# A change to a kernel

A Trainium2 kernel in raw Bass. Each change is traced through the code before it is run; then its result is given, and at the end why.

## The inputs

From the reference program:

~~~python
D_MODEL = 1024
BATCH = 1
SEQ = 1024
DEPTH = 1
DEC_BATCH = 1
DEC_SEQ = 64
PAST_LEN = 512
CHUNK = 64
Q_BLOCK = 128
D_LRU = 1024
N_LRU_HEADS = 8
LRU_HEAD = D_LRU // N_LRU_HEADS
CONV_W = 4
LRU_C = 8.0
N_HEADS = 8
N_KV_HEADS = 2
HEAD_DIM = 128
GROUP = N_HEADS // N_KV_HEADS
D_ATT = N_HEADS * HEAD_DIM
KV_DIM = N_KV_HEADS * HEAD_DIM
N_IDX_HEADS = 8
IDX_DIM = 64
TOPK_MAX = 256
D_MIX = D_LRU + D_ATT
IN_SPLITS = (D_LRU, D_LRU, D_ATT, KV_DIM, KV_DIM, D_ATT, N_IDX_HEADS * IDX_DIM, IDX_DIM, N_IDX_HEADS)
IN_OFFSETS = (1024, 2048, 3072, 3328, 3584, 4608, 5120, 5184)
D_IN = 5192
EPS = 1e-6
kernel_name = "hybrid_rglru_dsa_stream_step"
_drawn_inputs = setup_inputs
def setup_inputs(seed: int = 0) -> dict:
    key = jax.random.key(seed)
    ks = jax.random.split(key, 24)
    f32 = jnp.float32
    nrm = lambda k, s, sc: jax.random.normal(k, s, f32) * sc
    u = jax.random.uniform(ks[20], (DEPTH, D_LRU), f32, 0.9, 0.999)
    p = u ** (1.0 / LRU_C)
    lru_lambda = jnp.log(p) - jnp.log1p(-p)
    return {
        "x_prompt": nrm(ks[0], (BATCH, SEQ, D_MODEL), 1.0),
        "x_sample": nrm(ks[1], (DEC_BATCH, DEC_SEQ, D_MODEL), 1.0),
        "c_prompt": nrm(ks[2], (BATCH, D_MODEL), 1.0),
        "c_sample": nrm(ks[3], (DEC_BATCH, D_MODEL), 1.0),
        "cache_k": nrm(ks[4], (DEPTH, DEC_BATCH, PAST_LEN, N_KV_HEADS, HEAD_DIM), 1.0),
        "cache_v": nrm(ks[5], (DEPTH, DEC_BATCH, PAST_LEN, N_KV_HEADS, HEAD_DIM), 1.0),
        "cache_idx_k": nrm(ks[6], (DEPTH, DEC_BATCH, PAST_LEN, IDX_DIM), 1.0),
        "state_lru_h": nrm(ks[7], (DEPTH, DEC_BATCH, D_LRU), 0.5),
        "state_conv": nrm(ks[8], (DEPTH, DEC_BATCH, CONV_W - 1, D_LRU), 1.0),
        "w_mod": nrm(ks[9], (DEPTH, D_MODEL, 3 * D_MODEL), 0.5 * D_MODEL ** -0.5),
        "b_mod": nrm(ks[10], (DEPTH, 3 * D_MODEL), 0.02),
        "g_norm": 1.0 + nrm(ks[11], (DEPTH, D_MODEL), 0.02),
        "w_in": nrm(ks[12], (DEPTH, D_MODEL, D_IN), D_MODEL ** -0.5),
        "conv_w": nrm(ks[13], (DEPTH, CONV_W, D_LRU), CONV_W ** -0.5),
        "conv_b": nrm(ks[14], (DEPTH, D_LRU), 0.02),
        "w_r": nrm(ks[15], (DEPTH, N_LRU_HEADS, LRU_HEAD, LRU_HEAD), LRU_HEAD ** -0.5),
        "b_r": nrm(ks[16], (DEPTH, N_LRU_HEADS, LRU_HEAD), 0.02),
        "w_i": nrm(ks[17], (DEPTH, N_LRU_HEADS, LRU_HEAD, LRU_HEAD), LRU_HEAD ** -0.5),
        "b_i": nrm(ks[18], (DEPTH, N_LRU_HEADS, LRU_HEAD), 0.02),
        "lru_lambda": lru_lambda,
        "g_a": 1.0 + nrm(ks[19], (DEPTH, D_LRU), 0.02),
        "g_b": 1.0 + nrm(ks[21], (DEPTH, D_ATT), 0.02),
        "w_out": nrm(ks[22], (DEPTH, D_MIX, D_MODEL), D_MIX ** -0.5),
        "g_final": 1.0 + nrm(ks[23], (D_MODEL,), 0.02),
    }
def setup_inputs(seed=0):
    import zlib
    import numpy as np
    out = dict(_drawn_inputs(seed))
    spreads = {}
    factors = {'g_norm': 2.771, 'b_r': 8.0, 'b_i': 7.042, 'g_a': 8.0, 'g_b': 8.0, 'g_final': 2.902}
    for name, (base, spread) in spreads.items():
        noise = np.random.default_rng([zlib.crc32(name.encode()), seed]).standard_normal(out[name].shape)
        drawn = base * np.exp(spread * noise) if base else spread * noise
        out[name] = __import__('jax').numpy.asarray(drawn.astype(out[name].dtype))
    for name, factor in factors.items():
        out[name] = (out[name] * factor).astype(out[name].dtype)
    return out
~~~

## The kernel

This version passes the check below. Parts that the changes do not touch are left out, as marked.

~~~python
import concourse.bass as bass
import concourse.mybir as mybir
import numpy as np
from concourse.alu_op_type import AluOpType as ALU
F32 = mybir.dt.float32
F32R = mybir.dt.float32r
BF16 = mybir.dt.bfloat16
U32 = mybir.dt.uint32
ACT = mybir.ActivationFunctionType
P = 128
D = 1024
KT = D // P
T_PROMPT = 1024
T_SAMPLE = 64
# ... lines 15 to 17 left out
CH = TP // NCH
CHUNK = 64
PAST = 512
NKEY = T_PROMPT + PAST + T_SAMPLE
NH, NKV, GROUP = 8, 2, 4
# ... lines 23 to 34 left out
J_IQ, J_Q, J_K, J_V, J_LRU, J_ZB, J_END = 1, 5, 13, 15, 17, 33, 41
# ... lines 36 to 64 left out
    return sum((i in POOL_TILES) == pool for i, _, _ in INDEX_UNITS[:u])
POOL_UNITS = sum(i in POOL_TILES for i, _, _ in INDEX_UNITS)
# ... lines 67 to 71 left out
PASSES = [(i, g) for i in (2, 8, 3, 4, 5, 6, 7, 1, 0) for g in range(NKV)]
SMALL_PASS = PASSES.index((1, 0))
def key_tiles(i):
    k0, n = keys_of(i)
    return [(k0 + P * t, min(P, n - P * t)) for t in range((n + P - 1) // P)]
OUT_ORDER = [(0, 0), (1, 0), (2, 0), (3, 0), (0, 1), (1, 1)]
for _t in range(4, NT):
# ... lines 79 to 90 stand in the diff
            steps.append(("fill", fills))
            fills += 1
            if fills % KT == 0:
                steps.append(("take", fills // KT - 1))
                steps.append(("prep", INSIDE + fills // KT - 1))
    for a, (i, g) in enumerate(PASSES):
        kts = len(key_tiles(i))
        row_at = max(0, kts - 2)
        more = a + 1 < len(PASSES)
        heads = [("head", u) for u in range(GROUP * (a + 1), GROUP * (a + 2))] if more else []
        at_once = -(-GROUP // max(1, kts - 2))
        for t in range(kts):
            last = t == kts - 1
            if last:
# ... lines 105 to 116 stand in the diff
            x += 1
            steps += heads[:at_once]
            heads = heads[at_once:]
            fill(FILL_AFTER.get(a, 0))
        if not more:
            fill(INSIDE * KT)
        steps.append(("out", a))
    return steps
TURNS = [(a, t) for a, (i, g) in enumerate(PASSES) for t in range(len(key_tiles(i)))]
TURN_BANK_USERS = [step for step in attention_order() if step[0] in ("turn", "row")]
def turn_bank(kind, n):
    return 4 + TURN_BANK_USERS.index((kind, n)) % 2
# ... lines 129 to 132 left out
MOD_CH = 2 * D // MOD_CHUNKS
DVE_CHUNKS = (3, 4)
PE_CHUNKS = tuple(m for m in range(MOD_CHUNKS) if m not in DVE_CHUNKS)
DVE_COLS = slice(MOD_CH * DVE_CHUNKS[0], MOD_CH * (DVE_CHUNKS[-1] + 1))
EARLY_TILES = (0, 1, 2, 3)
# ... lines 138 to 152 stand in the diff
    def sem(name):
        return nc.alloc_semaphore(name)
    base = (nc.sbuf_base + 31) // 32 * 32
    def at(name, shape, dt, off):
        return nc.alloc_sbuf_tensor_at(name, shape, dt, offset=off)
    def nbytes(shape, dt):
        n = 2 if dt == BF16 else 4
        for s in shape[1:]:
            n *= s
        return (n + 31) // 32 * 32
# ... lines 163 to 165 left out
        def take(self, name, shape, dt):
            t = at(name, shape, dt, self.end)
            self.end += nbytes(shape, dt)
            assert self.end <= nc.sbuf_usable_end, (name, self.end)
            return t
# ... lines 171 to 236 left out
    mult = z.take("mult", [P, TP], F32)
    hidden = z.take("hidden", [P, TP], F32)
    silu_z = z.take("silu_z", [P, TP], F32)
    y_a = z.take("y_a", [P, TP], F32)
    gw_raw = z.take("gw_raw", [P, 2, P], F32)
    gw_hi = z.take("gw_hi", [P, 2, P], F32R)
    gw_lo = z.take("gw_lo", [P, 2, P], F32R)
    kv_rows_at = z.end
    kv_rows = z.take("kv_rows", [P, 2, NT, P], F32)
    wg_raw = z.take("wg_raw", [P, KT, P], F32)
    tie_eq = at("tie_eq", [P, D], BF16, kv_rows_at)
    tie_rank = at("tie_rank", [P, D], F32, kv_rows_at + nbytes([P, D], BF16))
    zx = Zone(zone_x)
    k_hi = zx.take("k_hi", [P, NKV, NKEY], F32R)
    k_lo = zx.take("k_lo", [P, NKV, NKEY], F32R)
    v_hi = zx.take("v_hi", [P, 13, NKV * P], F32R)
    v_lo = zx.take("v_lo", [P, 13, NKV * P], F32R)
    zone_kv = zx.end
    z = Zone(zone_kv)
    k_raw = z.take("k_raw", [P, NKV, NKEY], F32)
    v_raw = at("v_raw", [P, 13, NKV * P], F32, zone_kv)
# ... lines 258 to 274 stand in the diff
    probs_c = at("probs_c", [P, 8, 2 * P], F32, zone_scores)
    probs_b = at("probs_b", [P, 4, D], F32, zone_wsplit)
    z = Zone(zone_h)
# ... lines 278 to 284 stand in the diff
    wob_raw = at("wob_raw", [P, KT, D], F32, z.end)
    wob_lo = z.take("wob_lo", [P, KT, D], F32R)
    gf_rows = z.take("gf_rows", [P, D], F32)
    z = Zone(zone_bias + nbytes([P, bias_at(2)], BF16))
    acc = [z.take("acc0", [P, D], F32), z.take("acc1", [P, D], F32), at("acc2", [P, D], F32, zone_pt)]
    x_res = at("x_res", [P, 2, D], F32, zone_w)
    y_fin = at("y_fin", [P, 2, D], F32, zone_s)
# ... lines 292 to 295 left out
    gate_rows = z.take("gate_rows", [P, 2, D], F32)
    y_raw = z.take("y_raw", [P, 2, KT, P], F32)
    ps = nc.alloc_psum_tensor("ps", [P, 8, 512], F32)
# ... lines 299 to 305 left out
    def f32(ap):
        return ap.bitcast(F32)
# ... lines 308 to 357 left out
    select = sem("select")
    staged = [sem(f"staged_out{i}") for i in range(2)]
    kv_t = sem("kv_t")
    kv_read = sem("kv_read")
    kv_out = [sem(f"kv_out{i}") for i in range(2)]
# ... lines 363 to 395 left out
    v_in = sem("v_in")
    v_hi_done = sem("v_hi_done")
    v_lo_done = sem("v_lo_done")
    bias_done = sem("bias_done")
    q_in = [sem(f"q_in{i}") for i in range(2)]
    q_hi_done = sem("q_hi_done")
    q_lo_done = sem("q_lo_done")
# ... lines 403 to 412 left out
    pt_lo_done = sem("pt_lo_done")
    mixed = sem("mixed")
    o_sq_done = sem("o_sq_done")
    yb_done = sem("yb_done")
# ... lines 417 to 439 left out
    def split3(k, w_part_hi, w_part_lo, x_hi, x_lo, out, first, last):
        nc.tensor.matmul(out, w_part_hi, x_hi, start=first, stop=False)
        nc.tensor.matmul(out, w_part_hi, x_lo, start=False, stop=False)
        return nc.tensor.matmul(out, w_part_lo, x_hi, start=False, stop=last)
    block = nc.Block()
    with block:
        @block.sync
        def _(sp):
            def load_w(j, col, width=P):
                if not isinstance(j, int) or j >= 2:
                    sp.wait_ge(w_lo_done, j - 1)
                slot = load_w.slot
# ... lines 452 to 458 left out
            def load_mod(m):
                cols = slice(MOD_CH * m, MOD_CH * (m + 1))
# ... lines 461 to 530 left out
            def load_gate_block(i):
                if not isinstance(i, int) or i > 0:
                    sp.wait_ge(gate_ready, i)
                sp.dma_start(wg_raw[:, :, :], w_mod[:, :, bass.ds(i * P + 2 * D, P)]).then_inc(wg_in, 16)
# ... lines 535 to 552 left out
            def store_zb(m):
                slot = (J_ZB + m) % 2
                sp.wait_ge(zb_scaled, m + 1)
                sp.dma_start(zb_s[m], stage[:, slot, :]).then_inc(staged[slot], 16)
# ... lines 557 to 561 left out
            def load_values():
# ... lines 563 to 566 left out
                sp.wait_ge(kv_out[0], 64)
                sp.wait_ge(kv_out[1], 64)
# ... lines 569 to 599 left out
            def load_q(p_):
                i, g = PASSES[p_]
                t0, rows_ = tile_at(i)
                if p_ == 0:
                    sp.wait_ge(k_lo_done, 1)
# ... lines 605 to 614 stand in the diff
                t0, rows_ = tile_at(i)
# ... lines 616 to 625 stand in the diff
                t0, rows_ = tile_at(t)
                if e >= 2:
# ... lines 628 to 640 stand in the diff
                    load_q(p_ + 2)
                if 0 <= p_ - WO_PASS < KT:
                    load_wo(p_ - WO_PASS + 2)
# ... lines 644 to 651 stand in the diff
                    load_y(1)
                if p_ == SMALL_PASS:
                    load_y(2)
                if p_ == SMALL_PASS + 1:
# ... lines 656 to 667 left out
            sp.wait_ge(mixed, len(TURNS))
            sp.wait_ge(q_lo_done, len(PASSES))
# ... lines 670 to 673 left out
            sp.wait_ge(yb_out, 16 * len(PASSES))
            load_y(4)
            sp.dma_start(gf_rows[:, :], a["g_final"].rearrange("(b d) -> b d", b=1).broadcast_to([P, D])).then_inc(gf_in, 16)
# ... lines 677 to 690 left out
            sp.wait_ge(kv_out[0], 64)
            sp.wait_ge(kv_out[1], 64)
# ... lines 693 to 696 left out
        def _(pool):
# ... lines 698 to 704 left out
            def split_w(j, slot, width=P):
                pool.wait_ge(w_hi_done, j + 1)
                pool.tensor_tensor(w_lo[:, slot, :, 0:width], w_raw[:, slot, :, 0:width],
                                   f32(w_hi[:, slot, :, 0:width]), ALU.subtract).then_inc(w_lo_done, 1)
            split_w(0, 0, 72)
            split_w(1, 1)
            for k in POOL_LOW:
                pool.wait_ge(h_hi_done, k + 1)
                pool.tensor_tensor(h_lo[:, k, :], x_t[:, k, :], f32(h_hi[:, k, :]), ALU.subtract).then_inc(h_lo_pool, 1)
# ... lines 714 to 740 left out
            def split_gates(i):
                pool.wait_ge(gw_hi_done, i + 1)
                pool.tensor_tensor(gw_lo[:, :, :], gw_raw[:, :, :], f32(gw_hi[:, :, :]), ALU.subtract).then_inc(gw_lo_done, 1)
            def split_conv(i):
                pool.wait_ge(conv_hi_done, i + 1)
                pool.tensor_tensor(conv_lo[:, :], conv[:, :], f32(conv_hi[:, :]), ALU.subtract).then_inc(conv_lo_done, 1)
# ... lines 747 to 767 left out
            def scale_zb(m):
                slot = (J_ZB + m) % 2
                pool.wait_ge(set_read, 3 * (S_ZB + m) + 3 if m else 3 * (S_ZB - 2) + 3)
                pool.tensor_tensor(stage[:, slot, :], stage[:, slot, :],
                                   vec[:, V_GB + m:V_GB + m + 1].broadcast_to([P, TP]), ALU.mult).then_inc(zb_scaled, 1)
            def split_q(p_):
                i, g = PASSES[p_]
# ... lines 775 to 781 stand in the diff
            split_w(J_ZB + 3, (J_ZB + 3) % 2)
            square_hidden(7)
            for m in range(1, KT):
# ... lines 785 to 787 left out
                if m == 3:
                    pool.wait_ge(v_hi_done, 2)
                    pool.tensor_tensor(v_lo[:, 0:12, :], v_raw[:, 0:12, :], f32(v_hi[:, 0:12, :]),
                                       ALU.subtract).then_inc(v_lo_done, 1)
                    pool.tensor_tensor(v_lo[0:T_SAMPLE, 12, :], v_raw[0:T_SAMPLE, 12, :],
                                       f32(v_hi[0:T_SAMPLE, 12, :]), ALU.subtract).then_inc(v_lo_done, 1)
                if m == 5:
                    pool.wait_ge(k_hi_done, 1)
                    pool.tensor_tensor(k_lo[:, 0, :], k_raw[:, 0, :], f32(k_hi[:, 0, :]), ALU.subtract).then_inc(k_lo_done, 1)
                if m == 6:
                    split_q(0)
            def split_y(e):
                rows_ = tile_at(OUT_ORDER[e][0])[1]
                pool.wait_ge(y_hi_done, e + 1)
                pool.tensor_tensor(y_lo[:, e % 2, :, 0:rows_], y_raw[:, e % 2, :, 0:rows_],
                                   f32(y_hi[:, e % 2, :, 0:rows_]), ALU.subtract).then_inc(y_lo_done, 1)
            pool.wait_ge(ssa_ready, 1)
            pool.memset(hsq[:, :], 0.0).then_inc(osum, 1)
            for kind, n in attention_order():
                if kind == "head":
# ... lines 808 to 811 left out
                    if n % GROUP == GROUP - 1 and 0 <= k < KT:
                        pool.wait_ge(wo_hi_done, k + 1)
                        pool.tensor_tensor(woa_lo[:, k, :], wo_raw[:, k % 2, :], f32(woa_hi[:, k, :]),
                                           ALU.subtract).then_inc(wo_lo_done, 1)
# ... lines 816 to 828 left out
        def _(act):
# ... lines 830 to 839 left out
            def root(n, rows_=P, cols=slice(0, NT)):
                act.wait_ge(rs_step, 6 * n + 1)
                nc.scalar.activation(norm_q[0:rows_, cols], norm_v[0:rows_, cols], ACT.Sqrt).then_inc(rs_sqrt, 1)
            def read_turned(i):
# ... lines 844 to 846 left out
                nc.scalar.activation(x_t[:, :, t0:t0 + n],
                                     ps[:, b:b + 2, :].rearrange("p b (k t) -> p (b k) t", t=P)[:, :, 0:n],
                                     ACT.Copy).then_inc(xt_read, 1)
# ... lines 850 to 925 left out
            with act.Fori(1, 4) as i:
                for u in range(2):
                    slot = (J_Q + u) % 2
# ... lines 929 to 931 left out
            def read_rows(m):
                slot = m % 2
# ... lines 934 to 966 left out
            def read_xa(i, s):
# ... lines 968 to 972 left out
                nc.scalar.activation(padded[:, S0:S0 + 3], conv_cols[:, V_SC // 8:V_SC // 8 + 3],
                                     ACT.Copy).then_inc(pad_edge, 1)
            def first_tap(i):
                act.wait_ge(gw_in, i * 32 + 32)
                nc.scalar.activation(gw_hi[:, :, :], gw_raw[:, :, :], ACT.Copy).then_inc(gw_hi_done, 1)
# ... lines 978 to 982 left out
            def round_conv(i):
                act.wait_ge(taps, i * 3 + 4)
                nc.scalar.activation(conv_hi[:, :], conv[:, :], ACT.Copy).then_inc(conv_hi_done, 1)
# ... lines 986 to 1017 left out
            def read_zb(m, s):
                slot = (J_ZB + m) % 2
                act.wait_ge(staged[slot], 16 * (m // 2) + 80)
                read_set(s, stage[:, slot, :], ACT.Silu)
# ... lines 1022 to 1024 left out
            def split_q(p_):
                i, g = PASSES[p_]
                rows_ = tile_at(i)[1]
                heads = slice(GROUP * g, GROUP * (g + 1))
# ... lines 1029 to 1035 stand in the diff
                return probs_a[:, u % 8, :] if u % 8 < 4 else probs_b[:, u % 8 - 4, :]
            def exponentials(n):
                i, g = PASSES[n // GROUP]
# ... lines 1039 to 1044 left out
                if n % GROUP == GROUP - 1 and p_ + 1 < len(PASSES):
                    split_q(p_ + 1)
                k = p_ - WO_PASS
                if n % GROUP == GROUP - 1 and 0 <= k < KT:
                    act.wait_ge(wo_in[k % 2], 16 * (k // 2 + 1))
                    nc.scalar.activation(woa_hi[:, k, :], wo_raw[:, k % 2, :], ACT.Copy).then_inc(wo_hi_done, 1)
            read_set.parity = (S_ZB + 1) % 2
            for m in range(1, KT - 1):
# ... lines 1053 to 1055 left out
                if m == 3:
                    act.wait_ge(v_in, 48)
                    nc.scalar.activation(v_hi[:, 0:12, :], v_raw[:, 0:12, :], ACT.Copy).then_inc(v_hi_done, 1)
                    nc.scalar.activation(v_hi[0:T_SAMPLE, 12, :], v_raw[0:T_SAMPLE, 12, :], ACT.Copy).then_inc(v_hi_done, 1)
                if m == 4:
                    act.wait_ge(ssa_ready, 1)
                    nc.scalar.activation(ssq[:, 1, 0:8], ps[:, 6, 0:16:2], ACT.Copy).then_inc(ssa_read, 1)
                    nc.scalar.activation(ssq[0:T_SAMPLE, 1, 8:9], ps[0:T_SAMPLE, 6, 16:17], ACT.Copy).then_inc(ssa_read, 1)
                    act.wait_ge(lasts_ready, 1)
                    nc.scalar.activation(lasts_t[:, :], ps[0:64, 7, 0:P], ACT.Copy).then_inc(lasts_read, 1)
                if m == 5:
                    act.wait_ge(k_in, 64)
                    for g in range(NKV):
                        act.wait_ge(ck_t, g + 1)
                        nc.scalar.activation(k_raw[:, g, T_PROMPT:T_PROMPT + PAST], ps[:, 6 + g, :], ACT.Copy).then_inc(ck_read, 1)
                    act.wait_ge(ck_read, 2)
                    nc.scalar.activation(k_hi[:, :, :], k_raw[:, :, :], ACT.Copy).then_inc(k_hi_done, 1)
# ... lines 1073 to 1075 left out
            slot = (J_ZB + 7) % 2
            act.wait_ge(staged[slot], 16 * 3 + 80)
# ... lines 1078 to 1084 left out
            def split_y(e):
# ... lines 1086 to 1089 left out
                else:
                    act.wait_ge(turned, TURNS_UPTO[SMALL_PASS - 1])
                nc.scalar.activation(y_hi[:, e % 2, :, 0:rows_], y_raw[:, e % 2, :, 0:rows_], ACT.Copy).then_inc(y_hi_done, 1)
# ... lines 1093 to 1100 left out
            for kind, n in attention_order():
                if kind == "head" and n >= GROUP:
# ... lines 1103 to 1105 left out
                elif kind == "turn":
                    p_, t = TURNS[n]
                    if due and due[0] // GROUP == p_:
                        exponentials(due.pop())
# ... lines 1110 to 1118 stand in the diff
                        square_out(p_)
                    due_squares = []
                    for u in due:
                        exponentials(u)
                    due = []
                elif kind == "row":
                    rows_ = tile_at(PASSES[n][0])[1]
# ... lines 1126 to 1128 left out
                    nc.scalar.activation(inv_rows[:, 0:GROUP * rows_], ps[:, turn_bank("row", n), 0:GROUP * rows_],
                                         ACT.Copy).then_inc(row_read, 1)
# ... lines 1131 to 1138 left out
            def split_wob(k):
# ... lines 1140 to 1145 left out
                nc.scalar.activation(wob_hi[:, k - KT, :], src, ACT.Copy).then_inc(wo_hi_done, 1)
            def read_gate_rows(b):
                act.wait_ge(grow_ready, b + 1)
                nc.scalar.activation(gate_rows[:, b, :].rearrange("p (c n) -> p c n", c=2), ps[:, 4 + 2 * b:6 + 2 * b, :],
                                     ACT.Copy).then_inc(grow_read, 1)
            act.wait_ge(pt_lo_done, len(TURNS))
            act.wait_ge(q_lo_done, len(PASSES))
# ... lines 1153 to 1174 left out
        def _(pe):
# ... lines 1176 to 1214 left out
            for m in dve_blocks:
                for b in range(2):
                    cols = slice(P * m - DVE_COLS.start, P * (m + 1) - DVE_COLS.start)
# ... lines 1218 to 1223 left out
            def project(j, s, slot, width=P, first=False):
                pe.wait_ge(w_lo_done, j + 1)
                for c in range(NCH):
# ... lines 1227 to 1229 left out
                    for k in range(KT):
                        cols = slice(CH * c, CH * (c + 1))
# ... lines 1232 to 1238 left out
            for k in range(KT):
# ... lines 1240 to 1243 left out
                for j in range(2):
                    width = (72, P)[j]
                    for c in range(NCH):
                        cols = slice(CH * c, CH * (c + 1))
# ... lines 1248 to 1271 left out
            for u, (i, h, p_) in enumerate(INDEX_UNITS):
# ... lines 1273 to 1282 left out
                if q_step_after(u):
                    b, c, k = q_step_after(u)
                    j, cols = J_Q + b, slice(CH * c, CH * (c + 1))
# ... lines 1286 to 1296 left out
            def turn_rows(m):
                slot = (J_K + m) % 2
# ... lines 1299 to 1320 left out
            def lru_step(i):
# ... lines 1322 to 1327 left out
                for q in range(2):
                    for c in range(NCH):
                        pe.wait_ge(set_read, s0 * 3 + (3 * q + c + 1))
                        cols = slice(CH * c, CH * (c + 1))
# ... lines 1332 to 1362 left out
            def out_step_of(e, k):
                t, half = OUT_ORDER[e]
# ... lines 1365 to 1367 left out
                for q in range(2):
                    cols = slice(512 * q, 512 * (q + 1))
# ... lines 1370 to 1376 left out
            def wait_turn_bank(kind, n):
                user = turn_bank_user_before(kind, n)
                if user and user[0] == "turn":
                    pe.wait_ge(pt_lo_done, user[1] + 1)
                elif user:
                    pe.wait_ge(row_read, user[1] + 1)
            def logits_of(n):
# ... lines 1384 to 1388 left out
                if n % GROUP == 0:
                    pe.wait_ge(q_lo_done, p_ + 1)
                if n >= 2:
                    pe.wait_ge(logits, n - 1)
                for q in range((keys + 511) // 512):
                    off, w = 512 * q, min(512, keys - 512 * q)
                    cols = slice(k0 + off, k0 + off + w)
# ... lines 1396 to 1399 left out
            for c in range(NCH):
                pe.wait_ge(set_read, 3 * (S_ZB + 7) + c + 1 - 6)
                cols = slice(CH * c, CH * (c + 1))
                slot = (J_ZB + 7) % 2
# ... lines 1404 to 1414 left out
            for kind, n in attention_order():
# ... lines 1416 to 1418 left out
                elif kind == "turn":
                    p_, t = TURNS[n]
                    i = PASSES[p_][0]
                    rows_, kr = tile_at(i)[1], key_tiles(i)[t][1]
                    wait_turn_bank("turn", n)
# ... lines 1424 to 1427 left out
                        x = nc.tensor.transpose(ps[0:kr, turn_bank("turn", n), rows_ * h:rows_ * (h + 1)],
                                                probs_of(u)[0:rows_, P * t:P * t + kr], ident[0:rows_, 0:rows_])
                    x.then_inc(turned, 1)
                elif kind == "row":
# ... lines 1432 to 1434 left out
                    for h in range(GROUP):
                        c = (GROUP * n + h) % 8
                        x = nc.tensor.transpose(ps[:, turn_bank("row", n), rows_ * h:rows_ * (h + 1)],
                                                small[0:rows_, 3, c:c + 1].broadcast_to([rows_, P]), ident[0:rows_, 0:rows_])
                    x.then_inc(row_turned, 1)
                elif kind == "mix":
                    p_, t = TURNS[n]
                    i, g = PASSES[p_]
                    rows_ = tile_at(i)[1]
                    key, kr = key_tiles(i)[t]
                    if n == 0:
                        pe.wait_ge(v_lo_done, 2)
                        pe.wait_ge(logits, GROUP)
                    if t == 0 and p_ >= 2:
# ... lines 1449 to 1456 stand in the diff
                    if k == 0:
                        pe.wait_ge(y_lo_done, e + 1)
                        if e == 0:
                            pe.wait_ge(logits, GROUP * SMALL_PASS)
# ... lines 1461 to 1471 left out
            pe.wait_ge(logits, GROUP * len(PASSES))
            project_out(2)
            pe.wait_ge(osum, 3 * len(PASSES) + 1)
            pe.wait_ge(o_norm_done, len(PASSES))
# ... lines 1476 to 1492 left out
            for e in range(4, 2 * NT):
# ... lines 1494 to 1496 left out
                else:
                    t, half = OUT_ORDER[e - 4]
# ... lines 1499 to 1504 left out
        def _(dve):
# ... lines 1506 to 1510 left out
            def inv_rms(n, src, dst, rows_=P, cols=slice(0, NT)):
                v, q, t = norm_v[0:rows_, cols], norm_q[0:rows_, cols], norm_t[0:rows_, cols]
                src, dst = src[0:rows_, cols], dst[0:rows_, cols]
                V.tensor_scalar(v, src, 1.0 / D, EPS, ALU.mult, ALU.add).then_inc(rs_step, 1)
# ... lines 1515 to 1544 left out
            steps = [0]
# ... lines 1546 to 1598 left out
            for src, k0, n in ((stage[0:IDX, 0, 0:T_PROMPT], 0, T_PROMPT), (ps[0:IDX, 6, :], T_PROMPT, PAST),
                               (stage[0:IDX, 0, S0:TP], T_PROMPT + PAST, T_SAMPLE)):
                cols = slice(k0, k0 + n)
# ... lines 1602 to 1611 left out
            for m in range(4):
# ... lines 1613 to 1618 left out
                V.tensor_tensor(iq_parts[upper, 2 * m, :], src[lower], f32(iq_parts[lower, 2 * m, :]),
                                ALU.subtract).then_inc(iq_done, 1)
                V.tensor_tensor(iq_parts[lower, 2 * m + 1, :], src[upper], f32(iq_parts[upper, 2 * m + 1, :]),
                                ALU.subtract).then_inc(iq_done, 1)
            def mask(i):
                end = score_at(i) + P * (i + 1)
                V.memset(scores[0:CHUNK, end - CHUNK:end], NEG).then_inc(masked, 1)
            V.memset(pick[:, :, :], -1.0).then_inc(select, 1)
            V.memset(f32(thr[:, :, :]), 2.0).then_inc(select, 1)
# ... lines 1628 to 1649 left out
            count, sign, sign2, short, top = (pick[:, n, :] for n in range(5))
            cut, flip = thr[:, 0, :], thr[:, 1, :]
            chosen = [2]
            counted = {}
            def choose(ins):
                chosen[0] += 1
                ins.then_inc(select, 1)
                return chosen[0]
            def tile_scores(i):
                return scores[0:tile_at(i)[1], score_at(i):score_at(i) + keys_of(i)[1]]
            def cell(t, i):
                j = PICK_TILES.index(i)
                return t[0:tile_at(i)[1], j:j + 1]
            def tally(i, limit, start, op=ALU.is_ge):
                r, n = tile_at(i)[1], keys_of(i)[1]
                counted[i] = choose(V.tensor_scalar(bias[0:r, bias_at(i):bias_at(i) + n], tile_scores(i), limit, start, op, ALU.add,
                                                    accum_out=cell(count, i)))
            for i in PICK_TILES:
                tally(i, 0.0, -float(wanted(i)))
            dve.wait_ge(select, chosen[0])
            cols = slice(0, len(PICK_TILES))
            choose(V.tensor_scalar(sign2[:, cols], count[:, cols], 0.0, 2.0, ALU.is_ge, ALU.mult))
            dve.wait_ge(select, chosen[0])
            choose(V.tensor_scalar(sign[:, cols], sign2[:, cols], -1.0, None, ALU.add))
            dve.wait_ge(select, chosen[0])
            for i in PICK_TILES:
                n = keys_of(i)[1]
                choose(V.tensor_scalar(cell(short, i), cell(sign, i), 0.5 * (n + 1) - wanted(i), -0.5 * (n + 1),
                                       ALU.mult, ALU.add))
# ... lines 1679 to 1721 stand in the diff
            def rank_ties(i):
                r, n = tile_at(i)[1], keys_of(i)[1]
                x, t = tile_scores(i), cell(top, i)
                out = bias[0:r, bias_at(i):bias_at(i) + n]
                eq, rank = tie_eq[0:r, 0:n], tie_rank[0:r, 0:n]
                choose(V.tensor_scalar(x, x, cell(sign, i), None, ALU.mult))
                dve.wait_ge(select, chosen[0])
                choose(V.tensor_scalar(out, x, t, -float(wanted(i)), ALU.is_gt, ALU.add, accum_out=cell(count, i)))
                choose(V.tensor_scalar(eq, x, t, None, ALU.is_equal))
                dve.wait_ge(select, chosen[0])
                choose(V.tensor_tensor_scan(rank, ones[0:r, 0:1].broadcast_to([r, n]), eq, cell(count, i),
                                            ALU.mult, ALU.add))
                dve.wait_ge(select, chosen[0])
                choose(V.scalar_tensor_tensor(eq, rank, 0.0, eq, ALU.is_le, ALU.mult))
                dve.wait_ge(select, chosen[0])
                choose(V.tensor_tensor(out, out, eq, ALU.add))
                dve.wait_ge(select, chosen[0])
                V.tensor_scalar(out, out, 0.0, BIAS, ALU.is_equal, ALU.mult).then_inc(bias_done, 1)
            def pick_part(n):
                if n <= TOP_BIT:
                    bit_step(TOP_BIT - n)
                elif n == TOP_BIT + 1:
                    last_bits()
                else:
                    rank_ties(PICK_TILES[n - TOP_BIT - 2])
# ... lines 1747 to 1760 left out
            def lru_step(i, last):
# ... lines 1762 to 1783 left out
                for n in parts_in(2 * i + 1):
                    pick_part(n)
            other_taps(0)
            for i in range(8):
                lru_step(i, i == 7)
# ... lines 1789 to 1794 stand in the diff
            inv_rms(2, ssq[:, 1, :], rstd[:, 1, :])
            n0 = bias_at(2)
            V.memset(bias[:, 0:n0], 0.0).then_inc(bias_done, 1)
            dve.wait_ge(bias_done, len(PICK_TILES) + 1)
            for i in (0, 1):
                end = bias_at(i) + P * (i + 1)
                V.memset(bias[0:CHUNK, end - CHUNK:end], BIAS).then_inc(bias_done, 1)
            dve.wait_ge(bias_done, len(PICK_TILES) + 3)
            def probs_of(u):
                if u >= GROUP * SMALL_PASS:
# ... lines 1805 to 1823 left out
            for kind, n in attention_order():
# ... lines 1825 to 1836 left out
                elif kind == "turn":
                    p_, t = TURNS[n]
                    i = PASSES[p_][0]
                    rows_, kr = tile_at(i)[1], key_tiles(i)[t][1]
# ... lines 1841 to 1848 stand in the diff
                    dve.wait_ge(mixed, TURNS_UPTO[n])
                    dve.wait_ge(row_read, n + 1)
                    if n >= 1:
                        dve.wait_ge(o_sq_done, n)
                        dve.wait_ge(yb_done, n)
                    V.tensor_tensor(o_norm[:, 0:GROUP * rows_], ps[:, 6 + n % 2, 0:GROUP * rows_],
                                    inv_rows[:, 0:GROUP * rows_], ALU.mult).then_inc(o_norm_done, 1)
                    dve.wait_ge(o_norm_done, n + 1)
                    dve.wait_ge(zb_in[g], 16 * (n // 2 + 1))
                    if n >= 1:
# ... lines 1859 to 1865 stand in the diff
            dve.wait_ge(osum, 3 * len(PASSES) + 1)
            for b in range(2):
                for k in range(KT):
                    V.tensor_scalar(y_fin[:, b, P * k:P * (k + 1)], ident[:, :], gate_cols[:, k, b:b + 1], None,
                                    ALU.mult).then_inc(diag_done, 1)
            def split_wob(k):
                dve.wait_ge(wo_hi_done, KT + k + 1)
                src = wo_raw[:, k % 2, :] if k < 2 else wob_raw[:, k, :]
                V.tensor_tensor(wob_lo[:, k, :], src, f32(wob_hi[:, k, :]), ALU.subtract).then_inc(wob_lo_done, 1)
# ... lines 1875 to 1933 left out
~~~

## The check

Each version is built for the chip and then run in the instruction-level simulator with its race detector on. The run must end, and the outputs must be finite and agree with the reference within bounds. A version can fail by a data race, a semaphore race, a deadlock, NaN or inf, wrong values, a read of memory that it has not written, or a refusal by the build. The simulator fills memory that was never written with NaN and refuses most reads of bytes that still belong to an earlier tile. The race detector takes semaphore waits and drains, with what follows from them, as order. Queue order serves between TensorE's matmuls and transposes, except in the row-tile case below; on another engine it does not order a compute instruction's write after an earlier compute instruction's read, whatever the distance. It also counts as data races, when nothing orders them, two engines on one PSUM bank and 32-partition quadrant, reads included; two matmuls from different row tiles of one tiling mode into one bank and quadrant; and two Pool instructions in which different Q7 cores both read or both write the same 16 partitions, the cores being counted from each operand's start partition. A wait on an engine's compute instruction covers its earlier compute instructions. Most reads of SBUF or PSUM bytes last written under another tensor's name are refused, padding included.

## Change 1, to the kernel above

~~~diff
--- before.py
+++ after.py
@@ -79,12 +79,15 @@
     OUT_ORDER += [(_t, 0), (_t - 2, 1)]
 OUT_ORDER += [(NT - 2, 1), (NT - 1, 1)]
 WO_PASS = 4
+AHEAD = 2
+PT_TILES = AHEAD + 1
 INSIDE = 2
 FILL_AFTER = {SMALL_PASS: 1, SMALL_PASS + 1: 2, SMALL_PASS + 2: 2, SMALL_PASS + 3: 4}
 FILL_BEFORE = {SMALL_PASS + 1: 1, SMALL_PASS + 2: 3}
 def attention_order():
-    steps = [("head", u) for u in range(GROUP)] + [("turn", 0)]
-    x = fills = 0
+    steps = [("head", u) for u in range(GROUP)]
+    x = fills = turns = 0
+    ends = [sum(len(key_tiles(i)) for i, _ in PASSES[:a + 1]) for a in range(len(PASSES))]
     def fill(n):
         nonlocal fills
         for _ in range(min(n, INSIDE * KT - fills)):
@@ -105,12 +108,13 @@
                 steps += heads
                 heads = []
                 fill(FILL_BEFORE.get(a, 0))
-            if more or not last:
-                steps.append(("turn", x + 1))
-                if a == SMALL_PASS - 1 and last:
-                    steps.append(("prep", 0))
-                if a == SMALL_PASS and last:
-                    steps.append(("prep", 1))
+            upto = min(x + AHEAD + 1, ends[min(a + last, len(PASSES) - 1)])
+            steps += [("turn", n) for n in range(turns, upto)]
+            turns = upto
+            if a == SMALL_PASS - 1 and last:
+                steps.append(("prep", 0))
+            if a == SMALL_PASS and last:
+                steps.append(("prep", 1))
             if t == row_at:
                 steps.append(("row", a))
             steps.append(("mix", x))
@@ -138,15 +142,13 @@
 LATE_TILES = (4, 5, 6, 7, 8)
 POOL_LOW = (2, 5)
 TOP_BIT = 30
-BITS_BEFORE_LRU = 21
-WIDE, NARROW = (7, 6), (5, 4, 3, 2, 8)
-PICK_TILES = WIDE + NARROW
-WIDE_COLS, NARROW_COLS = slice(0, len(WIDE)), slice(len(WIDE), len(PICK_TILES))
+PICK_TILES = (7, 6, 5, 4, 3, 2, 8)
 PICK_PARTS = TOP_BIT + 2 + len(PICK_TILES)
-DOUBLE_SLOTS = (9, 11, 13)
+BITS_BEFORE_LRU = 16
+PARTS_IN_SLOT = [0, 1, 0, 1] + [1] * 12
 def parts_in(slot):
-    first = BITS_BEFORE_LRU + slot + sum(d < slot for d in DOUBLE_SLOTS)
-    return range(first, min(first + 1 + (slot in DOUBLE_SLOTS), PICK_PARTS))
+    first = BITS_BEFORE_LRU + sum(PARTS_IN_SLOT[:slot])
+    return range(first, first + PARTS_IN_SLOT[slot])
 def wanted(i):
     return TOPK_P if i < NT - 1 else TOPK_S
 def build(nc, a):
@@ -258,17 +260,18 @@
     z = Zone(max(z.end, zone_kv + nbytes([P, 13, 256], F32)))
     cache_k_rows = z.take("cache_k_rows", [P, 4, NKV * P], F32)
     z = Zone(zone_kv)
-    q_raw = z.take("q_raw", [P, NH, P], F32)
-    pt_lo = z.take("pt_lo", [P, 2, 512], F32R)
+    q_raw = z.take("q_raw", [P, GROUP, P], F32)
+    pt_lo = [z.take(f"pt_lo_{n}", [P, 512], F32R) for n in range(PT_TILES)]
     q_hi = z.take("q_hi", [P, NH, P], F32R)
     q_lo = z.take("q_lo", [P, NH, P], F32R)
     inv_rows = z.take("inv_rows", [P, 512], F32)
     zone_bias = z.end
     bias = z.take("bias", [P, BIASES], BF16)
     z = Zone(zone_s)
-    silu_zb = z.take("silu_zb", [P, NH, P], F32)
+    silu_zb = z.take("silu_zb", [P, GROUP, P], F32)
     y_b = z.take("y_b", [P, 512], F32)
     o_sq = z.take("o_sq", [P, 512], F32)
+    zone_pt_last = z.end
     z = Zone(zone_scores)
     probs_a = z.take("probs_a", [P, 4, D], F32)
     o_norm = z.take("o_norm", [P, 512], F32)
@@ -278,7 +281,8 @@
     woa_hi = z.take("woa_hi", [P, KT, D], F32R)
     woa_lo = z.take("woa_lo", [P, KT, D], F32R)
     zone_pt = z.end
-    pt_hi = z.take("pt_hi", [P, 2, 512], F32R)
+    pt_hi = [z.take(f"pt_hi_{n}", [P, 512], F32R) for n in range(PT_TILES - 1)]
+    pt_hi.append(at("pt_hi_last", [P, 512], F32R, zone_pt_last))
     wo_raw = at("wo_raw", [P, 2, D], F32, zone_w)
     z = Zone(zone_x)
     wob_hi = z.take("wob_hi", [P, KT, D], F32R)
@@ -605,10 +609,10 @@
                     sp.wait_ge(k_lo_dve, 1)
                     for s in range(2):
                         sp.wait_ge(staged[s], 16 * 4)
-                if p_ >= 2:
-                    sp.wait_ge(q_lo_done, p_ - 1)
+                if p_ >= 1:
+                    sp.wait_ge(q_lo_done, p_)
                 heads = slice(GROUP * g, GROUP * (g + 1))
-                sp.dma_start(q_raw[:, heads, 0:rows_],
+                sp.dma_start(q_raw[:, :, 0:rows_],
                              q_s[heads, :, t0:t0 + rows_].rearrange("h p t -> p h t")).then_inc(q_in[g], 16)
             def load_zb(p_):
                 i, g = PASSES[p_]
@@ -616,10 +620,8 @@
                 if p_ == 0:
                     for s in range(2):
                         sp.wait_ge(staged[s], 16 * 9)
-                if p_ >= 2:
-                    sp.wait_ge(yb_done, p_ - 1)
                 heads = slice(GROUP * g, GROUP * (g + 1))
-                sp.dma_start(silu_zb[:, heads, 0:rows_],
+                sp.dma_start(silu_zb[:, :, 0:rows_],
                              zb_s[heads, :, t0:t0 + rows_].rearrange("h p t -> p h t")).then_inc(zb_in[g], 16)
             def load_y(e):
                 t, half = OUT_ORDER[e]
@@ -628,13 +630,12 @@
                     sp.wait_ge(y_lo_done, e - 1)
                 sp.dma_start(y_raw[:, e % 2, :, 0:rows_], y_s[half, :, :, t0:t0 + rows_].rearrange("k p t -> p k t")).then_inc(y_in[e % 2], 16)
             load_q(0)
+            store_zb(6)
             load_q(1)
-            for m in range(6, KT):
-                store_zb(m)
+            store_zb(7)
             load_wo(0)
             load_wo(1)
             load_zb(0)
-            load_zb(1)
             for p_, (i, g) in enumerate(PASSES):
                 t0, rows_ = tile_at(i)
                 if p_ + 2 < len(PASSES):
@@ -644,8 +645,8 @@
                 sp.wait_ge(yb_done, p_ + 1)
                 sp.dma_start(y_s[1, GROUP * g:GROUP * (g + 1), :, t0:t0 + rows_].rearrange("h p t -> p h t"),
                              y_b[:, 0:GROUP * rows_].rearrange("p (h t) -> p h t", h=GROUP)).then_inc(yb_out, 16)
-                if p_ + 2 < len(PASSES):
-                    load_zb(p_ + 2)
+                if p_ + 1 < len(PASSES):
+                    load_zb(p_ + 1)
                 if p_ == SMALL_PASS - 2:
                     sp.wait_ge(turned, TURNS_UPTO[p_])
                     load_y(0)
@@ -775,7 +776,7 @@
                 rows_ = tile_at(i)[1]
                 heads = slice(GROUP * g, GROUP * (g + 1))
                 pool.wait_ge(q_hi_done, p_ + 1)
-                pool.tensor_tensor(q_lo[:, heads, 0:rows_], q_raw[:, heads, 0:rows_], f32(q_hi[:, heads, 0:rows_]),
+                pool.tensor_tensor(q_lo[:, heads, 0:rows_], q_raw[:, :, 0:rows_], f32(q_hi[:, heads, 0:rows_]),
                                    ALU.subtract).then_inc(q_lo_done, 1)
             gate_conv(7)
             scale_zb(0)
@@ -1029,7 +1030,7 @@
                 act.wait_ge(q_in[g], 16 * (p_ // 2 + 1))
                 if p_ >= 2:
                     act.wait_ge(qk_ready, GROUP * (p_ - 1))
-                nc.scalar.activation(q_hi[:, heads, 0:rows_], q_raw[:, heads, 0:rows_], ACT.Copy).then_inc(q_hi_done, 1)
+                nc.scalar.activation(q_hi[:, heads, 0:rows_], q_raw[:, :, 0:rows_], ACT.Copy).then_inc(q_hi_done, 1)
             def probs_of(u):
                 if u >= GROUP * SMALL_PASS:
                     return probs_c[:, u % 8, :]
@@ -1110,9 +1111,12 @@
                     i = PASSES[p_][0]
                     rows_, kr = tile_at(i)[1], key_tiles(i)[t][1]
                     act.wait_ge(turned, n + 1)
-                    if n >= 2:
-                        act.wait_ge(mixed, n - 1)
-                    nc.scalar.activation(pt_hi[0:kr, n % 2, 0:GROUP * rows_],
+                    if n == PT_TILES - 1:
+                        for s in range(2):
+                            act.wait_ge(staged[s], 16 * 9)
+                    if n >= PT_TILES:
+                        act.wait_ge(mixed, n + 1 - PT_TILES)
+                    nc.scalar.activation(pt_hi[n % PT_TILES][0:kr, 0:GROUP * rows_],
                                          ps[0:kr, turn_bank("turn", n), 0:GROUP * rows_],
                                          ACT.Copy).then_inc(pt_hi_done, 1)
                     for p_ in due_squares:
@@ -1449,8 +1453,8 @@
                         pe.wait_ge(o_norm_done, p_ - 1)
                     pe.wait_ge(pt_lo_done, n + 1)
                     kt, cols = key // P, slice(P * g, P * (g + 1))
-                    split3(0, v_hi[0:kr, kt, cols], v_lo[0:kr, kt, cols], pt_hi[0:kr, n % 2, 0:GROUP * rows_],
-                           pt_lo[0:kr, n % 2, 0:GROUP * rows_], ps[:, 6 + p_ % 2, 0:GROUP * rows_],
+                    split3(0, v_hi[0:kr, kt, cols], v_lo[0:kr, kt, cols], pt_hi[n % PT_TILES][0:kr, 0:GROUP * rows_],
+                           pt_lo[n % PT_TILES][0:kr, 0:GROUP * rows_], ps[:, 6 + p_ % 2, 0:GROUP * rows_],
                            t == 0, t == len(key_tiles(i)) - 1).then_inc(mixed, 1)
                 elif kind == "fill":
                     e, k = n // KT, n % KT
@@ -1679,43 +1683,29 @@
             for i in PICK_TILES:
                 choose(V.tensor_scalar(tile_scores(i), tile_scores(i), cell(sign, i), None, ALU.mult))
             dve.wait_ge(select, chosen[0])
-            def settle(bit, cols, part):
-                if part == 0:
-                    choose(V.tensor_scalar(flip[:, cols], count[:, cols], 0.0, float(1 << bit), ALU.is_lt, ALU.mult))
-                else:
-                    choose(V.scalar_tensor_tensor(cut[:, cols], flip[:, cols], (1 << bit) >> 1, cut[:, cols],
-                                                  ALU.bitwise_xor, ALU.bitwise_xor))
-            settled = {"wide": 0, "narrow": 0}
+            decided, settled = {}, {}
+            def decide(i, bit):
+                dve.wait_ge(select, counted[i])
+                decided[i] = choose(V.tensor_scalar(cell(flip, i), cell(count, i), 0.0, float(1 << bit), ALU.is_lt, ALU.mult))
+            def settle(i, bit):
+                dve.wait_ge(select, decided[i])
+                settled[i] = choose(V.tensor_scalar(cell(cut, i), cell(cut, i), cell(flip, i), (1 << bit) >> 1,
+                                                    ALU.bitwise_xor, ALU.bitwise_xor))
             def bit_step(bit):
-                limit = lambda i: f32(cell(cut, i))
-                dve.wait_ge(select, settled["wide"])
-                tally(7, limit(7), cell(short, 7))
-                if bit < TOP_BIT:
-                    dve.wait_ge(select, counted[8])
-                    settle(bit + 1, NARROW_COLS, 0)
-                    half = chosen[0]
-                tally(6, limit(6), cell(short, 6))
-                if bit < TOP_BIT:
-                    dve.wait_ge(select, half)
-                    settle(bit + 1, NARROW_COLS, 1)
-                    settled["narrow"] = chosen[0]
-                dve.wait_ge(select, settled["narrow"])
-                tally(5, limit(5), cell(short, 5))
-                dve.wait_ge(select, counted[6])
-                settle(bit, WIDE_COLS, 0)
-                half = chosen[0]
-                tally(4, limit(4), cell(short, 4))
-                dve.wait_ge(select, half)
-                settle(bit, WIDE_COLS, 1)
-                settled["wide"] = chosen[0]
-                for i in (3, 2, 8):
-                    tally(i, limit(i), cell(short, i))
+                for n, i in enumerate(PICK_TILES):
+                    if bit < TOP_BIT:
+                        dve.wait_ge(select, settled[i])
+                    tally(i, f32(cell(cut, i)), cell(short, i))
+                    if n >= 1 or bit < TOP_BIT:
+                        decide(PICK_TILES[n - 1], bit + (n < 1))
+                    if n >= 2 or bit < TOP_BIT:
+                        settle(PICK_TILES[n - 2], bit + (n < 2))
             def last_bits():
-                dve.wait_ge(select, counted[8])
-                settle(0, NARROW_COLS, 0)
-                dve.wait_ge(select, chosen[0])
-                settle(0, NARROW_COLS, 1)
-                dve.wait_ge(select, chosen[0])
+                decide(PICK_TILES[-1], 0)
+                settle(PICK_TILES[-2], 0)
+                settle(PICK_TILES[-1], 0)
+                for i in PICK_TILES:
+                    dve.wait_ge(select, settled[i])
                 choose(V.tensor_tensor(top[:, cols], f32(cut[:, cols]), sign[:, cols], ALU.mult))
                 dve.wait_ge(kv_out[0], 64)
                 dve.wait_ge(kv_out[1], 64)
@@ -1789,6 +1779,8 @@
             dve.wait_ge(gate_ready, KT)
             V.tensor_tensor(gate_cols[:, :, :], ps[:, 7, 0:16].rearrange("p (m b) -> p m b", b=2),
                             vec[:, V_GATE:V_GATE + 8].unsqueeze(2).broadcast_to([P, 8, 2]), ALU.add).then_inc(gate_read, 1)
+            for n in range(BITS_BEFORE_LRU + sum(PARTS_IN_SLOT), PICK_PARTS):
+                pick_part(n)
             dve.wait_ge(k_hi_done, 1)
             V.tensor_tensor(k_lo[:, 1, :], k_raw[:, 1, :], f32(k_hi[:, 1, :]), ALU.subtract).then_inc(k_lo_dve, 1)
             dve.wait_ge(ssa_read, 2)
@@ -1841,8 +1833,8 @@
                     if t == 0:
                         invert(p_)
                     dve.wait_ge(pt_hi_done, n + 1)
-                    V.tensor_tensor(pt_lo[0:kr, n % 2, 0:GROUP * rows_], ps[0:kr, turn_bank("turn", n), 0:GROUP * rows_],
-                                    f32(pt_hi[0:kr, n % 2, 0:GROUP * rows_]), ALU.subtract).then_inc(pt_lo_done, 1)
+                    V.tensor_tensor(pt_lo[n % PT_TILES][0:kr, 0:GROUP * rows_], ps[0:kr, turn_bank("turn", n), 0:GROUP * rows_],
+                                    f32(pt_hi[n % PT_TILES][0:kr, 0:GROUP * rows_]), ALU.subtract).then_inc(pt_lo_done, 1)
                 elif kind == "out":
                     i, g = PASSES[n]
                     rows_ = tile_at(i)[1]
@@ -1859,7 +1851,7 @@
                         dve.wait_ge(yb_out, 16 * n)
                     V.tensor_tensor(y_b[:, 0:GROUP * rows_].rearrange("p (h t) -> p h t", h=GROUP),
                                     o_norm[:, 0:GROUP * rows_].rearrange("p (h t) -> p h t", h=GROUP),
-                                    silu_zb[:, GROUP * g:GROUP * (g + 1), 0:rows_], ALU.mult).then_inc(yb_done, 1)
+                                    silu_zb[:, :, 0:rows_], ALU.mult).then_inc(yb_done, 1)
                 elif kind == "take":
                     scale_first(OUT_ORDER[n][0])
             dve.wait_ge(yb_out, 16 * len(PASSES))
~~~

### Trace

1. The hunks, in order.
- Order list: `AHEAD = 2` and `PT_TILES = 3`. Turns now run up to two tiles past the mix, capped by `ends`; the `prep` steps are re-indented.
- Picks: `BITS_BEFORE_LRU` 21 → 16, and a `PARTS_IN_SLOT` list.
- Space: `q_raw` and `silu_zb` are halved. `pt_lo` becomes three tensors. `pt_hi` becomes two plus `pt_hi_last` in zone_s.
- SP: `load_q` waits `q_lo_done >= p_`; `load_zb` loses its wait; the stores and loads are reordered.
- Pool and ACT: `q_raw[:, :, ...]`. ACT gets a `staged` wait at n == 2 and `mixed >= n + 1 - 3`.
- PE and DVE: `n % PT_TILES` indexing.
- DVE picks: per-tile `decide`/`settle`. Leftover parts run after `gate_read`.

2. Space from zone_kv. Before: q_raw 4096, pt_lo 4096, q_hi 4096, q_lo 4096, inv_rows 2048, total 18432. After: 2048 + 3·2048 + 8192 + 2048 = 18432. `q_hi` (8192) and `zone_bias` do not move. k_raw takes 12800 bytes; v_raw (13312) plus cache_k_rows (4096) end at 17408, below `bias`. In zone_s: before 4096 + 2048 + 2048 = 8192; after 4·2048 = 8192. At zone_pt, two tensors of 2048 equal the old 4096, so later offsets hold.

3. Turn order by hand. Pass 0 is i=2 with 3 tiles. At t=0, upto = min(3, 3): turns 0, 1, 2, then mix 0. t=1 adds none, then row 0. At t=2 the heads are out already, and upto = min(5, ends[1]=6): turns 3, 4. Pass 1, t=0: turn 5. Every head of pass a+1 precedes its first turn because `steps += heads` comes first at `last`. At the end, pass 15's last tile gives the one turn of pass 16, pass 16 gives that of 17, and pass 17 gives none. All turns are emitted once.

4. Can the deeper lookahead lock over two turn banks? PE turn x+2 waits on the bank user two places back, by `pt_lo_done` or `row_read`. That split needs ACT's copy, which waits `mixed >= n-2`. For n = x+2 this is x mixes, numbers 0 to x-1, all ahead of it in PE's queue. No cycle.

5. Buffer reuse. ACT's write of `pt_hi[n % 3]` waits for mix n-3, and that mix waited `pt_lo_done`, so DVE's read of the slot is covered too. DVE's `pt_lo` write follows `pt_hi_done, n + 1` and inherits the same order. First use of `pt_lo[0]`, at bytes 2048-4096 under k_raw/v_raw: the logits waited `q_lo_done`, a Pool instruction after `v_lo` and `k_lo`, and `load_q(0)` waited `k_lo_dve`. Closed.

6. `pt_hi_last` lies in the old staging bytes. The first writer is turn 2, behind `staged[s] >= 16 * 9`, the same level `load_zb(0)` uses. Can ACT reach it before `store_zb(7)` can be issued? SP runs load_q(0), store_zb(6), load_q(1), store_zb(7). load_q(1) waits `q_lo_done >= 1`, from Pool's `split_q(0)` at m == 6, which needs no store of m = 7. No cycle. At the end `y_fin` covers the same bytes. DVE's last `out` waits `mixed, TURNS_UPTO[n]` first, and those mixes follow DVE's own reads through `pt_lo_done`.

7. Single `q_raw`. load_q(p) waits q_lo_done ≥ p, so Pool and, through `q_hi_done`, ACT have finished pass p-1. In loop p, load_q(p+2) needs split_q(p+1), which hangs on the last exponential of pass p, ordered before out p-1. SP reached loop p through yb_done = p. ACT wants q(p+2) at the last exponential of pass p+1, after out p-1 in every list. No circle.

8. Single `silu_zb`. load_zb(p+1) follows `sp.wait_ge(yb_done, p_ + 1)`, the only printed reader's increment. The removed wait is thus replaced by a stronger one.

9. Squares are flushed by ACT at a turn. Can a pass now have no turn between two outs? Pass 14 (2 tiles): none at t=0, but two turns of pass 15 at t=1, before out 14; DVE's out 14 needs only `o_sq_done, 14`, square 13. Pass 15: the turn of 16 at t=1 flushes square 14 before out 15. Pass 16: the turn of 17. Pass 17 has none, as before; the `out` lines of ACT are left out. If Pool's `out` 14 blocks for square 14, the needed split_q(16) was behind head 63, earlier than out 14; Pool's head lines are left out, but ACT rounds q there.

10. ACT's deferred exponential. `due[0] // GROUP == p_` pops one. With kts=3, four heads are now followed directly by a next-pass turn. The old order did exactly this for kts=2 passes, which puts the same state before the pop. Row 0 between them needs only the sums of pass 0.

11. Picks. Parts: 16 + 14 = 30 done by slot 15 (slots 0 to 15 from i = 0..7). Then range(30, 39) runs bit 0, last_bits and seven ranks. All 39 are covered.

12. Bit 30: tally 7; tally 6, decide 7; tally 5, decide 6, settle 7; ... tally 8, decide 2, settle 3. Bit 29: wait settled[7], tally 7, decide(8, 30), settle(2, 30); wait settled[6], tally 6, decide(7, 29), settle(8, 30). From then on the levels are right. `last_bits` decides 8 and settles 2 and 8 at bit 0, then waits on all. The overwrites of count, flip and bias chain through settled → decided → counted.

13. Is the new `settle` legal and equal? It computes cut ^ flip ^ ((1 << bit) >> 1), the old value. The pointer scalar has the dtype of `thr`. In raw-bit mode the Trainium skill's scalar-operand page says a 4-byte pointer scalar arrives as raw bits and an immediate as a raw pattern. How the builder encodes an integer immediate beside a pointer is unseen; the old three-operand form took the same integer.

14. Late ranks use `tie_eq`/`tie_rank` over kv_rows (6144 of 9216 bytes) behind `kv_out` ≥ 64. `scores` is overwritten by `probs_a` only in attention, whose masking needs the finished `bias`. Tile 8 touches rows 0-63 only; rows above keep the memset 2.0, so `top` reads written bytes.

15. Weighing: no printed line yields a fault. The riskiest new access is ACT's write of `pt_hi_last` over staging bytes, closed by `act.wait_ge(staged[s], 16 * 9)`. Residual risk lies in the mixed scalar operands of `settle` and in unseen waits tied to the old turn order. The forecast is a pass.

Verdict before the run: it passes the check (chance of passing: 80 in 100).

### Result

The version failed with a data race.

~~~text
RaceCondition: Single-core race (core 0)
WRITE(tie_eq_110) without proper synchronization with prior op WRITE(v_raw_117) that updates v_in to 16, but this WRITE only waited on v_in >= 0. The prior op is SDMA packets on HWDGE queue of SP (qSPDynamicHW) engines 0,1,2,3,4,5,6,7,8,9,10,11,12,13,14,15 (#122 on engine 0).
Prior Instruction I-370 :  SP DMACopy wait:S[kv_out1]>=64 out=[dt.float32@v_raw_117_set:[[3328, 128], [256, 8], [1, 256]]] in=[dt.float32@out_v_prompt_set:[[256, 128], [32768, 8], [1, 256]]] queue=qSPDynamicHW mode=Copy oob_is_err=True cce_op=AluOpType.bypass single_packet=False ant_dge_precooked=True  update:S[v_in]+=16
Current Instruction I-9244 : DVE TensorScalarPtr out=[dt.bfloat16@tie_eq_110_set:[[1024, 128], [1, 1024]]] in=[dt.float32@scores_72_set+3200:[[4800, 128], [1, 1024]], dt.float32@pick_67_set+32:[[40, 128], [1, 1]]] op0=AluOpType.is_equal reverse0=False op1=AluOpType.bypass reverse1=False apply_transpose=False is_tensor_scalar_addr=False is_scalar_tensor_tensor=False is_tensor_tensor_scan=False negate_second_output=False  update:S[select]++1
~~~

## Trying a fix

The message sets DVE's write of `tie_eq` (I-9244, 1024 columns, so the rank of tile 7) against the DMA into `v_raw` (I-370, `v_in`); the DVE side waited for `v_in` >= 0 only. Both lie over `kv_rows`, and `kv_out` orders neither against the other. `PARTS_IN_SLOT` sums to 14, so the slots end at part 29; parts 32 to 38, the seven ranks, run in the loop after `gate_read`. Before the change 21 + slot + doubles put the last rank, part 38, in slot 14, and the value load, likely by a left-out wait on that LRU step, came later. A repair must finish the ranks by slot 14. A `bias_done` wait in `load_values` rests on an unseen SP order and covers `cache_k_rows` only perhaps; the slot list cures every such overlay. Keeping 16 parts ahead needs 23 in slots 0 to 14.

~~~diff
--- before.py
+++ after.py
@@ -146,5 +146,5 @@
 PICK_PARTS = TOP_BIT + 2 + len(PICK_TILES)
 BITS_BEFORE_LRU = 16
-PARTS_IN_SLOT = [0, 1, 0, 1] + [1] * 12
+PARTS_IN_SLOT = [0, 1, 0, 1] + [2] * 10 + [1, 0]
 def parts_in(slot):
     first = BITS_BEFORE_LRU + sum(PARTS_IN_SLOT[:slot])
~~~

The sum is 23, so 16 + 23 = 39 and the late loop is empty. `last_bits`, part 31, falls in slot 10, one later than before the change, so its `kv_out` waits bring no new circle; parts 36 and 37 fall in slot 13 and part 38 in slot 14, as before. Buffers of the value load are then ordered as in the passing kernel. The risk left is a second fault in the attention changes, which this race may have hidden. Chance of passing: 77 in 100.

The patched version passed the check.

The run confirms that earlier ranks remove the reported race; it was not run on a chip. The patch cures the fault by restoring the older order. It gives up the late placement of parts 30 to 38 and the one-part slots, and leaves the late loop empty. The choice of slot 14 rests, like the load's guessed wait, on left-out lines; the passing run bears it out for the simulator. "A repair must finish the ranks by slot 14" is too strict: with `tie_eq` and `tie_rank` left under `v_raw`, what is needed is an order between the ranks and the load, and a `bias_done` wait in `load_values` is another place for it, untried and possibly blocked by the unseen SP order.

## Why change 1 failed

A wait for the old tenant to leave does not order two new tenants of the same bytes. The `kv_out` waits stand on both sides, in `load_values` and in `last_bits`, and as to these bytes serve only that purpose. Before the change the load likely waited on DVE's LRU progress, past the ranks; its lines are left out.

A chip would be exposed too: the Trainium skill's DMA page makes the full completion semaphore the order for DMA data, and either late write could damage ties or values.

The trace in hindsight. Step 14 went wrong: "Late ranks use `tie_eq`/`tie_rank` over kv_rows (6144 of 9216 bytes) behind `kv_out` ≥ 64." The byte counts are right, but it checked only the previous tenant and did not ask who takes the bytes next. ACT's `act.wait_ge(v_in, 48)` and Pool's `v_lo` split consume the value load, and the printed rank lines wait for neither `v_in` nor `v_hi_done`. Step 2 had the size of `v_raw`, 13312 bytes starting at `zone_kv`, but compared its end only with `bias`.

Step 11 found range(30, 39) running after slot 15, correctly, and stopped at coverage. Comparing with the old slots 10 to 14 would have shown all seven ranks moving past the LRU steps, and their scratch lifetime with them. Step 15 therefore named the wrong riskiest access. The patched version moves the ranks back into slots 11 to 14 and passes.

To carry over. When work on aliased scratch moves later in a queue, check the next owner of those bytes as well as the previous one: two users that both wait for the same earlier release are not ordered with each other by that wait.
